# A change to a kernel

A Trainium2 kernel in raw Bass. Each change is traced through the code before it is run; then its result is given, and at the end why.

## The inputs

From the reference program:

~~~python
D_MODEL = 1024
BATCH = 1
SEQ = 512
DEPTH = 1
GLA_HEADS = 4
GLA_DK = 128
GLA_DV = 256
GLA_GATE_RANK = 16
GLA_GATE_NORM = 16.0
GLA_CHUNK = 64
SWA_HEADS = 16
SWA_KV_HEADS = 4
SWA_HEAD_DIM = 64
SWA_WINDOW = 128
SWA_BLOCK = 128
ROPE_THETA = 500000.0
ROPE_DIM = SWA_HEAD_DIM // 4
PEER_HEADS = 8
PEER_NKEYS = 128
PEER_EXPERTS = PEER_NKEYS * PEER_NKEYS
PEER_QDIM = 256
PEER_TOPK = 16
PEER_TOKEN_BLOCK = 128
NORM_EPS = 1e-6
GLA_KW = GLA_HEADS * GLA_DK
GLA_VW = GLA_HEADS * GLA_DV
SWA_QW = SWA_HEADS * SWA_HEAD_DIM
SWA_KVW = SWA_KV_HEADS * SWA_HEAD_DIM
IN_SPLITS = (GLA_KW, GLA_KW, GLA_VW, GLA_VW, GLA_GATE_RANK, SWA_QW, SWA_KVW, SWA_KVW, D_MODEL, D_MODEL)
IN_WIDTH = sum(IN_SPLITS)
IN_SPLIT_POINTS = tuple(int(v) for v in np.cumsum(IN_SPLITS)[:-1])
N_HEADS_A = 8
HEAD_DIM_A = 64
ROPE_DIM_A = HEAD_DIM_A // 4
NOPE_DIM_A = HEAD_DIM_A - ROPE_DIM_A
KV_RANK = 128
IDX_HEADS = 8
IDX_DIM = 32
IDX_ROPE_DIM = IDX_DIM // 4
TOPK_MAX = 256
N_HEADS_B = 8
def setup_inputs(seed=0):
    out = dict(first_inputs(seed))
    for name, value in second_inputs(seed + 1).items():
        if name != "x":
            out[name + "_2"] = value
    return out
def setup_inputs(seed=0):
    import zlib
    import numpy as np
    out = dict(_drawn_inputs(seed))
    spreads = {}
    factors = {'norm_mix_g': 3.385,
     'b_gk': 3.519,
     'gla_norm_g': 6.246,
     'q_norm_g': 8.0,
     'k_norm_g': 8.0,
     'attn_sinks': 64.0,
     'norm_ffn_g': 8.0,
     'w_peer_q': 3.375,
     'peer_sub_keys': 3.372,
     'peer_u': 3.667,
     'peer_v': 3.343,
     'g_mix_2': 3.458,
     'g_kv_2': 28.946,
     'g_out_a_2': 64.0,
     'g_out_b_2': 64.0,
     'g_ffn_2': 37.198}
    for name, (base, spread) in spreads.items():
        noise = np.random.default_rng([zlib.crc32(name.encode()), seed]).standard_normal(out[name].shape)
        drawn = base * np.exp(spread * noise) if base else spread * noise
        out[name] = jnp.asarray(drawn.astype(out[name].dtype))
    for name, factor in factors.items():
        out[name] = (out[name] * factor).astype(out[name].dtype)
    return out
~~~

## The kernel

This version passes the check below. Parts that the changes do not touch are left out, as marked.

~~~python
from contextlib import ExitStack
import numpy as np
import concourse.bass as bass
from concourse import mybir
F32 = mybir.dt.float32
F32R = mybir.dt.float32r
I32 = mybir.dt.int32
U32 = mybir.dt.uint32
ALU = mybir.AluOpType
ACT = mybir.ActivationFunctionType
AX = mybir.AxisListType
T, D = 512, 1024
NB = T // 128
NC = D // 128
EPS = 1e-6
NEG = -1e30
GONE = -3e38
# ... lines 18 to 21 left out
UNIT = 2048
def const_table():
    p = np.arange(128)
    cols, at = [], {}
    def add(name, a):
        a = np.asarray(a, np.float32).reshape(128, -1)
        at[name] = (sum(c.shape[1] for c in cols), a.shape[1])
# ... lines 29 to 31 left out
    same = (p[:, None] // 64) == (p[None, :] // 64)
# ... lines 33 to 37 left out
    add("causal", np.concatenate([np.zeros((128, 384)), np.where(p[None, :] <= p[:, None], 0, NEG)], 1))
    inv = (np.float32(THETA) ** (-np.arange(0, 16, 2, dtype=np.float32) / np.float32(16))).astype(np.float32)
    ang = np.arange(T, dtype=np.float32)[:, None] * inv[None, :]
    add("cos1", np.cos(ang).astype(np.float32).reshape(NB, 128, 8).transpose(1, 0, 2))
    add("sin1", np.sin(ang).astype(np.float32).reshape(NB, 128, 8).transpose(1, 0, 2))
    inv8 = (np.float32(THETA) ** (-np.arange(0, 8, 2, dtype=np.float32) / np.float32(8))).astype(np.float32)
# ... lines 44 to 50 stand in the diff
    return np.concatenate(cols, 1), at
class Tok:
    def __init__(self, sem=None, value=None):
        self.sem, self.value, self.used = sem, value, False
class Queue:
    def __init__(self, sem):
        self.sem, self.items, self.last, self.pending = sem, [], None, []
    def __call__(self, emit, *waits, chain=True):
        waits = [w for w in flat(waits) if w is not None]
        if chain and self.last is not None:
            waits.append(self.last)
# ... lines 62 to 65 left out
        tok = Tok(self.sem)
        self.items.append((emit, waits, tok))
        self.last = tok
        return tok
    def number(self):
        n = 0
        for _, _, tok in self.items:
            if tok.sem is self.sem and tok.used:
                n += 1
                tok.value = n
    def play(self, eng):
        seen = {}
        for emit, waits, tok in self.items:
            need = {}
            for w in waits:
                k = id(w.sem)
                if w.value > need.get(k, (None, 0))[1]:
                    need[k] = (w.sem, w.value)
# ... lines 84 to 88 left out
            if tok.sem is not self.sem:
                ins.then_inc(tok.sem, 16)
            elif tok.used:
                ins.then_inc(self.sem, 1)
def flat(x):
    for y in x:
        if isinstance(y, (list, tuple)):
# ... lines 96 to 102 stand in the diff
        ncst = sum(n for _, n in at.values())
        cst = ctx.enter_context(nc.sbuf_tensor("cst", [128, ncst], F32))
        Xt = ctx.enter_context(nc.sbuf_tensor("xres", [128, NB * D], F32))
        Hh = ctx.enter_context(nc.sbuf_tensor("ht_hi", [128, NC * T], F32R))
        Hl = ctx.enter_context(nc.sbuf_tensor("ht_lo", [128, NC * T], F32R))
        ring = ctx.enter_context(nc.sbuf_tensor("ring", [128, R * UNIT], F32))
        parts = ctx.enter_context(nc.sbuf_tensor("parts", [128, 2 * 2 * UNIT], F32R))
        SCR = 26632
        with nc.sbuf_tensor("scr_parts", [128, SCR], F32R) as scr_r:
            pass
        scr = ctx.enter_context(nc.sbuf_tensor("scr", [128, SCR], F32))
        PSt = ctx.enter_context(nc.psum_tensor("ps", [128, 8 * 512], F32))
        P = Queue(sem("s_pe"))
        A = Queue(sem("s_act"))
        V = Queue(sem("s_dve"))
        G = Queue(sem("s_pool"))
        S = Queue(sem("s_sp"))
        engines = [P, A, V, G]
        def c(name):
            o, n = at[name]
            return cst[:, o:o + n]
        X = Xt[:, :].rearrange("p (b d) -> p b d", b=NB)
        HTh = Hh[:, :].rearrange("p (c t) -> p c t", c=NC)
        HTl = Hl[:, :].rearrange("p (c t) -> p c t", c=NC)
        ident = c("ident")
        one = c("one")
        dma_count = {}
        def dma(s, dst, src, *waits):
            dma_count[id(s)] = dma_count.get(id(s), 0) + 16
            tok = Tok(s, dma_count[id(s)])
            waits = [w for w in flat(waits) if w is not None]
            for w in waits:
                w.used = True
            S.items.append((lambda e: e.dma_start(dst, src), waits, tok))
            return tok
        def barrier(*more):
            toks = [e.last for e in engines if e.last is not None] + [m for m in flat(more)]
            for e in engines:
                e.pending = e.pending + toks
            return toks
        def at_(o, n):
            assert o + n <= SCR
            return scr[:, o:o + n]
# ... lines 146 to 148 left out
        bank_free = [[] for _ in range(8)]
        bank_at = [0]
        held = set()
        def bank():
            while bank_at[0] % 8 in held:
                bank_at[0] += 1
            b = bank_at[0] % 8
            bank_at[0] += 1
            free = bank_free[b]
            bank_free[b] = []
            return b, PSt[:, b * 512:(b + 1) * 512], free
        slot_sem = [sem(f"s_slot{i}") for i in range(R)]
        slot_free = [[] for _ in range(R)]
        slot_open = [True] * R
        part_free = [[] for _ in range(2)]
# ... lines 164 to 169 left out
        def plan_cols(w, a, count, n=256, raw=False):
            for k in range(count):
                planned(NC * n, wcols(w, a + n * k, n), raw=raw)
        def load(m):
            i = m % R
            view = ring[:, i * UNIT:(i + 1) * UNIT]
            toks = [dma(slot_sem[i], dst(view), src, slot_free[i] if k == 0 else [])
# ... lines 177 to 179 left out
        def split(m):
            n, _, raw = plan[m]
            i, view, tl = loaded[m]
# ... lines 183 to 188 left out
            lo = parts[:, (2 * k + 1) * UNIT:(2 * k + 1) * UNIT + n]
# ... lines 190 to 223 left out
        def take_cols(n=256):
            k, (hi, lo), t = take()
            return k, (cview(hi, n), cview(lo, n)), t
        def evac_parts(hi, lo, src, *waits):
            t1 = A(lambda e: e.activation(hi, src, ACT.Copy), *waits, chain=False)
            t2 = V(lambda e: e.tensor_tensor(lo, src, hi.bitcast(F32), ALU.subtract), *waits, t1, chain=False)
# ... lines 230 to 234 left out
        s_x = [sem(f"s_x{b}") for b in range(NB)]
        def load_x(*waits):
            return [dma(s_x[b], X[:, b, :], inp["x"][0, b * 128:(b + 1) * 128, :], waits) for b in range(NB)]
        t_x = load_x()
        s_cst = sem("s_cst")
        t_cst = dma(s_cst, cst[:, :], inp["cst"])
        small_n = [0]
        def small(dst, src, *waits):
            small_n[0] += 1
            return dma(sem(f"s_small{small_n[0]}"), dst, src, *waits)
        def bcast(dst, row, *waits):
            return small(dst, row.partition_broadcast(128), *waits)
        P.pending += [t_cst]
        evac_i = [0]
        def evac(dst, src, *waits):
            evac_i[0] += 1
            if evac_i[0] % 2:
                return A(lambda e: e.activation(dst, src, ACT.Copy), *waits, chain=False)
            return V(lambda e: e.tensor_copy(dst, src), *waits, chain=False)
# ... lines 254 to 257 left out
        def transposes(src, dst, n, *waits, parted=False):
            toks = []
            for j0 in range(0, n, 4):
                k = min(4, n - j0)
                b, ps, free = bank()
                for j in range(j0, j0 + k):
                    t = P(lambda e, j=j, j0=j0, ps=ps: e.transpose(
                        ps[:, (j - j0) * 128:(j - j0 + 1) * 128], src(j), ident),
                        waits, free if j == j0 else [], chain=False)
                pv = ps[:, 0:k * 128].rearrange("p (k t) -> p k t", k=k)
                t = evac_parts(*dst(j0, k), pv, t) if parted else [evac(dst(j0, k), pv, t)]
                bank_free[b] = t
                toks += t
            return toks
        def matmuls(ps, pairs, *waits):
            n = len(pairs)
            for i, (l, r) in enumerate(pairs):
                t = P(lambda e, i=i, l=l, r=r: e.matmul(ps, l, r, start=(i == 0), stop=(i == n - 1)),
                      waits if i == 0 else [], chain=False)
            return t
        def norm_T(gain, shift, o, rows, t_gain, meanwhile=None):
# ... lines 279 to 318 left out
        def cols_major(wv, n0, th, tw):
            b, ps, free = bank()
            t = matmuls(ps, [x for cc in range(NC) for x in three(
                wv[0][:, cc, n0:n0 + 128], wv[1][:, cc, n0:n0 + 128], HTh[:, cc, :], HTl[:, cc, :])], th, tw, free)
            return b, ps, t
        def rows_major(wv, n, blk, th, tw):
            b, ps, free = bank()
            tk = slice(blk * 128, (blk + 1) * 128)
            t = matmuls(ps[:, 0:n], [x for cc in range(NC) for x in three(
                HTh[:, cc, tk], HTl[:, cc, tk], wv[0][:, cc, 0:n], wv[1][:, cc, 0:n])], th, tw, free)
            return b, ps, t
        def cview(v, n):
            return v[:, 0:NC * n].rearrange("p (c n) -> p c n", c=NC)
        def bc(ap, shape):
            return ap.broadcast_to(shape)
        def softmax_T(SS, H, L, PT, mrow, nrow, den, sink, es, logits, pt_free, fill):
            t_e, done = [], []
            def weights(g):
                hs = slice(4 * g, 4 * g + 4)
                t = V(lambda e: e.tensor_reduce(mrow[:, hs], SS[:, hs, :], AX.X, ALU.max), logits(g))
                if sink is not None:
                    t = V(lambda e: e.tensor_tensor(mrow[:, hs], mrow[:, hs], sink[:, hs], ALU.max))
                    V(lambda e: e.tensor_tensor(es[:, hs], sink[:, hs], mrow[:, hs], ALU.subtract))
                t = V(lambda e: e.tensor_scalar(nrow[:, hs], mrow[:, hs], -1.0, None, ALU.mult))
                for h in range(4 * g, 4 * g + 4):
                    t2 = A(lambda e, h=h: e.activation(SS[:, h, :], SS[:, h, :], ACT.Exp, bias=nrow[:, h:h + 1],
                                                       accum_out=den[:, h:h + 1]), t, chain=False)
                if sink is not None:
                    t2 = A(lambda e: e.activation(es[:, hs], es[:, hs], ACT.Exp), t)
                t_e.append(t2)
# ... lines 349 to 355 left out
            def turned(g, t):
                for kt in range(L // 128):
                    b, ps, free = bank()
                    for j in range(4):
                        t2 = P(lambda e, j=j, kt=kt, ps=ps: e.transpose(
                            ps[:, j * 128:(j + 1) * 128], SS[:, 4 * g + j, kt * 128:(kt + 1) * 128], ident), t,
                            free if j == 0 else [], chain=False)
                    bank_free[b] = [A(lambda e, kt=kt, ps=ps: e.activation(
                        PT[:, kt, 4 * g:4 * g + 4, :], ps.rearrange("p (k t) -> p k t", k=4), ACT.Copy), t2, pt_free,
                        chain=False)]
                    done.extend(bank_free[b])
# ... lines 367 to 399 left out
        w1, w2 = inp["w_in"], inp["w_in_2"]
# ... lines 401 to 431 left out
        def row(name):
            return inp[name] if len(inp[name].shape) == 1 else inp[name].rearrange("o d -> (o d)")
        t_g = bcast(at_(0, D), row("norm_mix_g"))
        def gla():
# ... lines 436 to 444 left out
            KE = at_(20480, 2048).rearrange("p (b n) -> p b n", b=NB)
# ... lines 446 to 589 left out
        th, OAT, bar, turn_a = gla()
# ... lines 591 to 629 left out
            def fill():
                next(rest, None)
# ... lines 632 to 690 left out
                def logits(g, n=n, L=L, SSv=SSv, k0=k0, before=before):
                    h0 = 4 * g
                    for par in range(2):
                        b, ps, free = bank()
                        for m in range(2):
                            h = h0 + par + 2 * m
                            t = matmuls(ps[:, m * L:(m + 1) * L],
                                        [(QT2[par * 64:par * 64 + 64, h // 2, n * 128:(n + 1) * 128],
                                          KT2[par * 64:par * 64 + 64, h // 4, k0:k0 + L])], free if m == 0 else [])
                        t = V(lambda e, ps=ps, h0=h0, par=par, L=L, SSv=SSv: e.scalar_tensor_tensor(
                            out=SSv[:, h0 + par:h0 + par + 3:2, :], in0=ps[:, 0:2 * L].rearrange("p (m k) -> p m k", m=2),
                            scalar=0.125, in1=bc(band[:, 256 - L:256].unsqueeze(1), [128, 2, L]),
                            op0=ALU.mult, op1=ALU.add), t, before, chain=False)
                        bank_free[b] = [t]
                    return t
# ... lines 706 to 726 left out
        def join(w1, th, MA, OBT):
            GT = at_(0, 4096).rearrange("p (c t) -> p c t", c=NC)
            MT = at_(4096, 4096).rearrange("p (c t) -> p c t", c=NC)
# ... lines 730 to 765 left out
        rows = join(w1, th, MA, OBT)
# ... lines 767 to 825 left out
        def peer(gain, shift, gate_row, rows, t_gain, keys, nq, aside, later):
# ... lines 827 to 861 left out
            OH = [parts_at(8192 + 2048 * r, 2048).rearrange("p (s q n) -> p s q n", s=4, q=4) for r in range(4)]
            HS = [at_(16384 + 512 * r, 512).rearrange("p (m q i) -> p m q i", m=2, q=2) for r in range(4)]
# ... lines 864 to 909 left out
            def top16(n, src, work, vals, idx, cost, *waits):
                for g in range(n):
                    V(lambda e, g=g: e.max(vals[:, g, 0:8], src[:, g, :]), waits if g == 0 else [], chain=(g == 0))
# ... lines 913 to 926 left out
            def choose():
                t_sc = [scores(tb) for tb in range(NB)]
                turned = None
                for tb in range(NB):
# ... lines 931 to 959 left out
                    for r, src in enumerate((IX[0], IX[1], GA.rearrange("p h k -> p (h k)"))):
                        turned = P(lambda e, r=r, src=src, ps=ps: e.transpose(ps[:, r * 128:(r + 1) * 128], src, ident),
# ... lines 962 to 968 left out
            def spread():
# ... lines 970 to 983 left out
                for u in range(17):
                    for k in range(8):
# ... lines 986 to 1003 left out
                        for m in range(2):
                            b, ps, free = bank()
                            pv = ps.rearrange("p (q s i) -> p q s i", q=2, s=2)
                            for q in range(2):
                                t2 = matmuls(pv[:, q, :, :], [(OH[r][:, 0, 2 * m + q, :], OH[r][:, 2:4, 2 * m + q, :])],
# ... lines 1009 to 1012 left out
                            t3 = A(lambda e, r=r, m=m, pv=pv: e.activation(HS[r][:, m, :, :], pv[:, :, 1, :], ACT.Copy),
# ... lines 1014 to 1042 left out
            while at_u < 2 * NU:
                if at_u == 2 * NU - 6:
                    for _ in aside:
                        pass
                    bar = [P.last, A.last, V.last, G.last, t_ms]
# ... lines 1048 to 1078 left out
            def down(u):
                i, (vh, vl), tw = take()
                vh, vl = [x.rearrange("p (j n) -> p j n", j=2) for x in (vh, vl)]
                for blk in range(NB):
                    for s in range(2):
                        b = 2 * blk + s
                        tk, sl = slice(blk * 128, (blk + 1) * 128), slice(s * 512, (s + 1) * 512)
                        pairs = [x for j in range(2) for x in three(
# ... lines 1087 to 1103 left out
            rows = [[] for _ in range(NB)]
            for blk in range(NB):
                for s in range(2):
                    b = 2 * blk + s
                    ps = PSt[:, b * 512:(b + 1) * 512]
                    xv = X[:, blk, s * 512:(s + 1) * 512]
# ... lines 1110 to 1119 left out
            return rows, after
        def keys1():
            i, v, tw = take()
            return i, (lambda j: v[:, j * 128:(j + 1) * 128]), tw
        def modulation1():
# ... lines 1125 to 1161 stand in the diff
            t_z = G(lambda e: e.memset(WUK, 0.0))
            t_z2 = G(lambda e: e.memset(KRP, 0.0))
            uk = inp["w_uk_2"].rearrange("(j r) n k -> r n j k", r=2)
            t_wuk = [small(WUK[r * 64 + 16:r * 64 + 64], uk[r], t_z) for r in range(2)]
            V(lambda e: e.tensor_copy(PF, POS), t_pos)
# ... lines 1167 to 1186 left out
            def rows_to(dst, n, toks):
                i, (hi, lo), tw = take()
                for blk in range(NB):
                    b, ps, t = rows_major((cview(hi, n), cview(lo, n)), n, blk, th, tw)
                    t = evac(dst[:, blk, :], ps[:, 0:n], t)
                    bank_free[b] = [t]
                    toks.append(t)
                part_free[i] = [P.last]
            rows_to(M2[:, :, 0:256], 256, t_m2)
            rows_to(M2[:, :, 256:448], 192, t_m2)
# ... lines 1197 to 1203 stand in the diff
                t_lat = V(lambda e, blk=blk: e.scalar_tensor_tensor(
                    out=LATN[:, blk, :], in0=M2[:, blk, 0:128], scalar=ssl[:, blk:blk + 1], in1=gkv, op0=ALU.mult,
                    op1=ALU.mult), t, t_gkv, chain=False)
            QAh = QA.rearrange("p b (h d) -> p b h d", h=8)
            IQh = M2[:, :, 144:400].rearrange("p b (h d) -> p b h d", h=8)
# ... lines 1209 to 1213 left out
            t_riq = rope(IQh[:, :, :, 0:4], IQh[:, :, :, 4:8], bc(ci.unsqueeze(2), [128, 4, 8, 4]),
                         bc(si.unsqueeze(2), [128, 4, 8, 4]), tmp4(128, "p (b h j) -> p b h j", b=4, h=8))
            rope(M2[:, :, 128:136], M2[:, :, 136:144], ca, sa, tmp4(32, "p (b j) -> p b j", b=4))
            rope(M2[:, :, 400:404], M2[:, :, 404:408], ci, si, tmp4(16, "p (b j) -> p b j", b=4))
            for r in range(2):
                V(lambda e, r=r: e.tensor_copy(KRP[:, :, 64 * r:64 * r + 16], M2[:, :, 128:144]), t_z2)
            for r in range(4):
                V(lambda e, r=r: e.tensor_copy(IKP[:, :, r, :], M2[:, :, 400:432]), chain=False)
# ... lines 1222 to 1387 stand in the diff
            for blk in range(NB):
                for s in range(2):
                    t = A(lambda e, blk=blk, s=s: e.activation(TB[:, 0, :], MIX[:, blk, 512 * s:512 * s + 512], ACT.Square,
                                                               accum_out=ssm[:, 2 * blk + s:2 * blk + s + 1]))
            t = rstd_of(ssm, 512, t)
            for blk in range(NB):
                for s in range(2):
                    mv = MIX[:, blk, 512 * s:512 * s + 512]
                    t_mx = V(lambda e, blk=blk, s=s, mv=mv: e.scalar_tensor_tensor(
                        out=mv, in0=mv, scalar=ssm[:, 2 * blk + s:2 * blk + s + 1], in1=go[:, 512 * s:512 * s + 512],
                        op0=ALU.mult, op1=ALU.mult), t, t_go, chain=False)
                t_mt = transposes(lambda j, blk=blk: MIX[:, blk, j * 128:(j + 1) * 128],
                                  lambda j0, k, blk=blk: MT[:, j0:j0 + k, blk * 128:(blk + 1) * 128], NC, t_mx)
            t_mt = [A.last, V.last]
            after = modulated(1, 8320, 10368, "g_ffn_2", bar, t_ms)
            rows = {}
            for s in range(4):
                i, v, tw = take()
                w = cview(v, 256)
                for blk in range(NB):
                    b, ps, free = bank()
                    t = matmuls(ps[:, 0:256], [(MT[:, cc, blk * 128:(blk + 1) * 128], w[:, cc, :]) for cc in range(NC)],
                                t_mt, tw, free)
# ... lines 1411 to 1417 stand in the diff
            return rows, after
        rows, (sh2, gs2, t_mod) = mixed(MIX, ga1, bar)
        def keys2():
            kd = at_(8192, 256)
            t = G(lambda e: e.memset(kd, 0.0))
# ... lines 1423 to 1426 left out
        rows, t_gf = peer(gs2, sh2, mod_d[5 * D:6 * D], rows, t_mod, keys2, 8, iter(()), final_gain)
# ... lines 1428 to 1432 left out
        for b in range(NB):
            t_n = V(lambda e, b=b: e.scalar_tensor_tensor(out=X[:, b, :], in0=X[:, b, :], scalar=ssf[:, b:b + 1], in1=gf,
                                                          op0=ALU.mult, op1=ALU.mult), t, t_gf, chain=False)
            finish.append(dma(sem(f"s_out{b}"), out[0, b * 128:(b + 1) * 128, :], X[:, b, :], t_n))
# ... lines 1437 to 1442 left out
        def _(e):
            S.play(e)
            for w in finish:
                e.wait_ge(w.sem, w.value)
        @block.scalar
        def _(e):
            A.play(e)
        @block.vector
        def _(e):
            V.play(e)
        @block.tensor
        def _(e):
            P.play(e)
        @block.gpsimd
        def _(e):
            G.play(e)
def _arrays(inputs):
    a = {k: np.asarray(v) for k, v in inputs.items()}
    table, at = const_table()
# ... lines 1462 to 1481 left out
         "g_out_a_2", "g_out_b_2", "w_out_2", "g_ffn_2", "w_peer_q_2", "peer_keys1_2", "peer_keys2_2", "peer_u_2",
         "peer_v_2", "g_final_2"]
def make(nc, sent, at, dbg=None):
    inp = {k: nc.dram_tensor(f"in_{k}", v.shape, mybir.dt.from_np(v.dtype), kind="ExternalInput").ap()
           for k, v in sent.items()}
# ... lines 1487 to 1494 stand in the diff
    sent, at = _arrays(inputs)
    nc = _bacc.Bacc("TRN2", target_bir_lowering=False, num_devices=1)
    make(nc, sent, at)
    r = _run(nc, [{f"in_{k}": v for k, v in sent.items()}], core_ids=[0])
    return r.results[0]["out_x"]
~~~

## The check

Each version is built for the chip and then run in the instruction-level simulator with its race detector on. The run must end, and the outputs must be finite and agree with the reference within bounds. A version can fail by a data race, a semaphore race, a deadlock, NaN or inf, wrong values, a read of memory that it has not written, or a refusal by the build. The simulator fills memory that was never written with NaN and refuses most reads of bytes that still belong to an earlier tile.

## Change 1, to the kernel above

~~~diff
--- before.py
+++ after.py
@@ -44,7 +44,7 @@
     add("inv", np.broadcast_to(np.concatenate([inv, inv8]), (128, 12)))
     r = p[:, None] % 64
     add("selA", np.concatenate([np.where(r < 8, 8.0, 0.0), np.where((r >= 8) & (r < 16), 8.0, 0.0)], 1))
-    h = np.arange(8)[None, :]
+    h = 2 * np.arange(4)[None, :] + p[:, None] // 64
     add("selBm", r == 8 + h)
     add("selBa", r == h)
     add("one", np.ones((128, 1)))
@@ -96,7 +96,7 @@
             yield from flat(y)
         else:
             yield y
-def build(nc, inp, out, at, gbuf, hbuf, mod_d, dbg=None):
+def build(nc, inp, out, at, gbuf, hbuf, xbuf, mod_d, dbg=None):
     with ExitStack() as ctx:
         def sem(name):
             return ctx.enter_context(nc.semaphore(name))
@@ -1125,37 +1125,47 @@
             return modulated(0, 4096, 6144, "g_mix_2", P.last, A.last, V.last, t_ms)
         rows, (sh1, gs1, t_mod) = peer(at_(12288, D), None, None, rows, t_gain, keys1, 16,
                                        modulation(22528, 26624, [e.last for e in engines]), modulation1)
+        s_xs = [sem(f"s_xs{b}") for b in range(NB)]
+        t_xs = [dma(s_xs[b], xbuf[b], X[:, b, :], rows[b]) for b in range(NB)]
         th = norm_T(gs1, sh1, 0, rows, t_mod)
         bar = barrier()
         ga1 = at_(SCR - 1024, D)
         t_ga1 = bcast(ga1, mod_d[2 * D:3 * D], bar, t_ms)
-        def sparse(w2, th, bar):
+        def mixers(w2, th, t_xs, bar):
             QA = at_(0, 2048).rearrange("p (b n) -> p b n", b=NB)
             KRP = at_(2048, 512).rearrange("p (b n) -> p b n", b=NB)
             IKP = at_(2560, 512).rearrange("p (b r n) -> p b r n", b=NB, r=4)
             RTMP = at_(3072, 1024)
             M2 = at_(8192, 1792).rearrange("p (b n) -> p b n", b=NB)
-            LATN = at_(9984, 512).rearrange("p (b n) -> p b n", b=NB)
-            LATT, KRT = at_(10496, 512), at_(11008, 512)
-            IQT = at_(11520, 1024).rearrange("p (j t) -> p j t", j=2)
-            IKT = at_(12544, 512)
-            QAT = at_(13056, 2048).rearrange("p (j t) -> p j t", j=4)
-            WUK = at_(15104, 512).rearrange("p (j r) -> p j r", j=4)
-            WUV = at_(15616, 512)
-            MIX = at_(16128, 4096).rearrange("p (b n) -> p b n", b=NB)
-            QL = at_(20224, 1024).rearrange("p (h t) -> p h t", h=8)
-            OL = QL
-            SCO, SCW = at_(21248, 512), at_(21760, 512)
-            RL = [at_(22928, 512), at_(23440, 512)]
-            AM = at_(23952, 512)
-            o = 24464
+            LATN = at_(10240, 512).rearrange("p (b n) -> p b n", b=NB)
+            LATT, KRT = at_(10752, 512), at_(11264, 512)
+            IQT = at_(11776, 1024).rearrange("p (j t) -> p j t", j=2)
+            IKT = at_(12800, 512)
+            QAT = at_(13312, 2048).rearrange("p (j t) -> p j t", j=4)
+            WUK = at_(15360, 512).rearrange("p (j r) -> p j r", j=4)
+            WUV = at_(15872, 512)
+            MIX = at_(16384, 4096).rearrange("p (b n) -> p b n", b=NB)
+            VB = MIX[:, :, 512:1024]
+            SCO = [None, at_(4096, 256), at_(4352, 384), at_(4736, 512)]
+            SCW = at_(5248, 512)
+            RL = [at_(5760, 512), at_(6272, 512)]
+            LF = at_(6784, 512).rearrange("p (b n) -> p b n", b=NB)
+            QL = [at_(20480 + 512 * k, 512).rearrange("p (h t) -> p h t", h=4) for k in range(2)]
+            B16 = at_(21504, 2048).rearrange("p (j k) -> p j k", j=4)
+            AM = [None, at_(23552, 256), at_(23808, 384), at_(24192, 512)]
+            QBT, KBT = [Xt[:, 2048 * k:2048 * k + 2048].rearrange("p (j t) -> p j t", j=4) for k in range(2)]
+            o = 24704
             gkv = at_(o, 128)
             ANG, KK, RR, RC = [at_(o + 128 + 48 * k, 48) for k in range(4)]
             SIN, COS = [at_(o + 320 + 48 * k, 48).rearrange("p (b j) -> p b j", b=NB) for k in range(2)]
             POS = at_(o + 416, 4).bitcast(I32)
             PF, ssl = at_(o + 420, 4), at_(o + 424, 4)
             IWS = at_(o + 428, 32).rearrange("p (b h) -> p b h", b=NB)
-            mrow, nrow, den, m8 = [at_(o + 460 + 8 * k, 8) for k in range(4)]
+            m8, fb = at_(o + 460, 8), at_(o + 468, 8)
+            FZ, FT = [at_(o + 476 + 32 * k, 32).rearrange("p (b h) -> p b h", b=NB) for k in range(2)]
+            mrow, nrow, den = [[at_(o + 540 + 12 * k + 4 * r, 4) for r in range(3)] for k in range(3)]
+            t_fb = bcast(fb, row("b_forget_2"), bar)
+            t_lf0 = G(lambda e: e.memset(LF, 0.0))
             t_gkv = bcast(gkv, row("g_kv_2"), bar)
             t_pos = small(POS, inp["positions_2"], bar)
             t_wuv = small(WUV, inp["w_uv_2"].rearrange("o r h d -> (o r) (h d)"), bar)
@@ -1197,7 +1207,7 @@
             for s in range(2):
                 rows_to(QA[:, :, 256 * s:256 * s + 256], 256, t_qa)
             for blk in range(NB):
-                t = A(lambda e, blk=blk: e.activation(SCO[:, 0:128], M2[:, blk, 0:128], ACT.Square,
+                t = A(lambda e, blk=blk: e.activation(SCW[:, 0:128], M2[:, blk, 0:128], ACT.Square,
                                                       accum_out=ssl[:, blk:blk + 1]), t_m2)
             t = rstd_of(ssl, 128, t)
             for blk in range(NB):
@@ -1222,166 +1232,198 @@
             t_iw = V(lambda e: e.tensor_scalar(IWS, M2[:, :, 432:440], 8.0 ** -0.5, None, ALU.mult))
             def by_block(j0, k, dst):
                 return dst.rearrange("p (b t) -> p b t", b=NB)[:, j0:j0 + k, :]
+            t_tr = []
+            for blk in range(NB):
+                t_tr += transposes(lambda j, blk=blk: M2[:, blk, 144 + j * 128:144 + (j + 1) * 128],
+                                   lambda j0, k, blk=blk: IQT[:, j0:j0 + k, blk * 128:(blk + 1) * 128], 2, t_riq)
+            t_tr += transposes(lambda j: IKP[:, j, :, :].rearrange("p r n -> p (r n)"),
+                               lambda j0, k: by_block(j0, k, IKT), 4, t_iw)
             for blk in range(NB):
                 transposes(lambda j, blk=blk: QA[:, blk, j * 128:(j + 1) * 128],
                            lambda j0, k, blk=blk: QAT[:, j0:j0 + k, blk * 128:(blk + 1) * 128], 4, t_rqa)
-                transposes(lambda j, blk=blk: M2[:, blk, 144 + j * 128:144 + (j + 1) * 128],
-                           lambda j0, k, blk=blk: IQT[:, j0:j0 + k, blk * 128:(blk + 1) * 128], 2, t_riq)
             transposes(lambda j: LATN[:, j, :], lambda j0, k: by_block(j0, k, LATT), 4, t_lat)
             transposes(lambda j: KRP[:, j, :], lambda j0, k: by_block(j0, k, KRT), 4, t_iw)
-            transposes(lambda j: IKP[:, j, :, :].rearrange("p r n -> p (r n)"), lambda j0, k: by_block(j0, k, IKT), 4, t_iw)
-            barrier(t_wuk, t_wuv)
-            def fill():
-                pass
-            before, pt_free = None, None
-            for n in range(NB):
-                L = 128 * (n + 1)
-                SS = at_(0, 8 * L).rearrange("p (h k) -> p h k", h=8)
-                PT = at_(4096, 8 * L).rearrange("p (k h q) -> p k h q", h=8, q=128)
-                tok = slice(n * 128, n * 128 + 128)
-                t_ql = []
-                for par in range(2):
-                    b, ps, free = bank()
-                    for m in range(4):
-                        t = matmuls(ps[:, m * 128:(m + 1) * 128],
-                                    [(WUK[par * 64:par * 64 + 64, m, :], QAT[par * 64:par * 64 + 64, m, tok])],
-                                    free if m == 0 else [])
-                    t = evac(QL[:, par:8:2, :], ps.rearrange("p (m q) -> p m q", m=4), t, pt_free)
-                    bank_free[b] = [t]
-                    t_ql.append(t)
-                if n == 0:
-                    am = c("causal")[:, 384:512]
-                    t_am = None
-                else:
-                    am = AM[:, 0:L]
-                    rl_free = [None, None]
-                    for h in range(8):
-                        b, ps, free = bank()
-                        lo = (h % 4) * 32
-                        t = matmuls(ps[:, 0:L], [(IQT[lo:lo + 32, h // 4, tok], IKT[lo:lo + 32, 0:L])], free)
-                        t = A(lambda e, h=h, ps=ps, L=L: e.activation(RL[h % 2][:, 0:L], ps[:, 0:L], ACT.Relu,
-                                                                      scale=32.0 ** -0.5), t, rl_free[h % 2], chain=False)
-                        bank_free[b] = [t]
-                        w = IWS[:, n, h:h + 1]
-                        if h == 0:
-                            t = V(lambda e, w=w, L=L: e.tensor_scalar(SCO[:, 0:L], RL[0][:, 0:L], w, None, ALU.mult), t)
-                        else:
-                            t = V(lambda e, w=w, h=h, L=L: e.scalar_tensor_tensor(
-                                out=SCO[:, 0:L], in0=RL[h % 2][:, 0:L], scalar=w, in1=SCO[:, 0:L], op0=ALU.mult, op1=ALU.add), t)
-                        rl_free[h % 2] = t
-                    V(lambda e, tok=tok: e.tensor_tensor(SCO[:, tok], SCO[:, tok], c("causal")[:, 384:512], ALU.add))
-                    for k in range(16):
-                        src = SCO if k == 0 else SCW
-                        V(lambda e, src=src, L=L: e.max(m8, src[:, 0:L]))
-                        V(lambda e, src=src, L=L: e.match_replace(SCW[:, 0:L], m8, src[:, 0:L], GONE))
-                    t_am = V(lambda e, L=L: e.tensor_scalar(AM[:, 0:L], SCW[:, 0:L], -2e38, NEG, ALU.is_gt, ALU.mult))
-                def logits(g, n=n, L=L, SS=SS, am=am, t_am=t_am, before=before, tok=tok, t_ql=t_ql):
-                    for h in range(4 * g, 4 * g + 4):
-                        lo = (h % 2) * 64
-                        b, ps, free = bank()
-                        t = matmuls(ps[:, 0:L], [(QL[:, h, :], LATT[:, 0:L]),
-                                                 (QAT[lo:lo + 64, h // 2, tok], KRT[lo:lo + 64, 0:L])], t_ql, free)
-                        t = V(lambda e, h=h, ps=ps, L=L, SS=SS, am=am: e.scalar_tensor_tensor(
-                            out=SS[:, h, :], in0=ps[:, 0:L], scalar=0.125, in1=am, op0=ALU.mult, op1=ALU.add),
-                            t, t_am, before, chain=False)
-                        bank_free[b] = [t]
-                    return t
-                t_pt, before = softmax_T(SS, 8, L, PT, mrow, nrow, den, None, None, logits, pt_free, fill)
-                t_ol = []
-                for hh in range(2):
-                    b, ps, free = bank()
-                    t = matmuls(ps.rearrange("p (h q) -> p h q", h=4),
-                                [(LATN[:, kt, :], PT[:, kt, 4 * hh:4 * hh + 4, :]) for kt in range(n + 1)], t_pt, free)
-                    t = evac(OL[:, 4 * hh:4 * hh + 4, :], ps.rearrange("p (h q) -> p h q", h=4), t)
-                    bank_free[b] = [t]
-                    t_ol.append(t)
-                b, ps, free = bank()
-                for h in range(8):
-                    t = matmuls(ps[:, h * 64:(h + 1) * 64], [(OL[:, h, :], WUV[:, h * 64:(h + 1) * 64])], t_ol, free)
-                t = evac(MIX[:, n, 0:512], ps, t)
-                bank_free[b] = [t]
-                pt_free = P.last
-            bar = barrier()
-            return M2, MIX, bar
-        M2, MIX, bar = sparse(w2, th, bar)
-        def forgetting(w2, th, M2, MIX, bar):
-            QBT, KBT = [at_(9984 + 2048 * k, 2048).rearrange("p (j t) -> p j t", j=4) for k in range(2)]
-            VB = at_(14080, 2048).rearrange("p (b n) -> p b n", b=NB)
-            B16 = at_(20224, 4096).rearrange("p (h k) -> p h k", h=8)
-            A16 = at_(24320, 512)
-            o = 24832
-            FZ, FT = at_(o, 32).rearrange("p (b h) -> p b h", b=NB), at_(o + 32, 32).rearrange("p (b h) -> p b h", b=NB)
-            fb, mrow, nrow, den = [at_(o + 64 + 8 * k, 8) for k in range(4)]
-            LF = at_(4096, 512).rearrange("p (b n) -> p b n", b=NB)
-            t_fb = bcast(fb, row("b_forget_2"), bar)
-            t_lf0 = G(lambda e: e.memset(LF, 0.0))
             V(lambda e: e.tensor_tensor(FZ, M2[:, :, 440:448], bc(fb.unsqueeze(1), [128, NB, 8]), ALU.add), t_fb)
             log_sigmoid(FZ, FT, LF[:, :, 0:8], V.last, t_lf0)
             V(lambda e: e.tensor_scalar(LF[:, :, 8:16], LF[:, :, 0:8], -1.0, None, ALU.mult))
             t_lf = V(lambda e: e.tensor_copy(LF[:, :, 64:80], LF[:, :, 0:16]))
+            rl_free = [None, None]
+            for n in range(1, NB):
+                L = 128 * (n + 1)
+                tok = slice(n * 128, n * 128 + 128)
+                for h in range(8):
+                    b, ps, free = bank()
+                    lo = (h % 4) * 32
+                    t = matmuls(ps[:, 0:L], [(IQT[lo:lo + 32, h // 4, tok], IKT[lo:lo + 32, 0:L])], t_tr, free)
+                    t = A(lambda e, h=h, ps=ps, L=L: e.activation(RL[h % 2][:, 0:L], ps[:, 0:L], ACT.Relu,
+                                                                  scale=32.0 ** -0.5), t, rl_free[h % 2], chain=False)
+                    bank_free[b] = [t]
+                    w = IWS[:, n, h:h + 1]
+                    if h == 0:
+                        t = V(lambda e, w=w, n=n, L=L: e.tensor_scalar(SCO[n], RL[0][:, 0:L], w, None, ALU.mult), t)
+                    else:
+                        t = V(lambda e, w=w, h=h, n=n, L=L: e.scalar_tensor_tensor(
+                            out=SCO[n], in0=RL[h % 2][:, 0:L], scalar=w, in1=SCO[n], op0=ALU.mult, op1=ALU.add), t)
+                    rl_free[h % 2] = t
+                V(lambda e, n=n, tok=tok: e.tensor_tensor(SCO[n][:, tok], SCO[n][:, tok], c("causal")[:, 384:512], ALU.add))
+            def choose():
+                for n in range(1, NB):
+                    L = 128 * (n + 1)
+                    for k in range(16):
+                        src = SCO[n] if k == 0 else SCW[:, 0:L]
+                        V(lambda e, src=src: e.max(m8, src))
+                        V(lambda e, src=src, L=L: e.match_replace(SCW[:, 0:L], m8, src, GONE))
+                        yield
+                    V(lambda e, n=n, L=L: e.tensor_scalar(AM[n], SCW[:, 0:L], -2e38, NEG, ALU.is_gt, ALU.mult))
+            choice = choose()
+            def best(k):
+                for _ in range(k):
+                    next(choice, None)
+            def kept(dst, src, *waits):
+                return A(lambda e: e.activation(dst, src, ACT.Copy), *waits, chain=False)
+            for dst in (QBT, KBT):
+                for s in range(2):
+                    i, v, tw = take_cols()
+                    best(8)
+                    for j in range(2):
+                        b, ps, t = cols_major(v, j * 128, th, tw)
+                        bank_free[b] = [kept(dst[:, 2 * s + j, :], ps, t, t_xs)]
+                    part_free[i] = [P.last]
+            for s in range(2):
+                i, v, tw = take_cols()
+                best(8)
+                for blk in range(NB):
+                    b, ps, t = rows_major(v, 256, blk, th, tw)
+                    bank_free[b] = [kept(VB[:, blk, 256 * s:256 * s + 256], ps[:, 0:256], t)]
+                part_free[i] = [P.last]
             b, ps, free = bank()
             for sb in range(NB):
                 t = P(lambda e, sb=sb, ps=ps: e.matmul(ps[:, sb * 128:512], LF[:, sb, :], c("uo")[:, 0:512 - sb * 128],
                                                       start=(sb == 0), stop=(sb == NB - 1), skip_group_check=True),
                       t_lf, free, chain=False)
+            best(49)
+            A16 = IQT[:, 0, :]
             V(lambda e, ps=ps: e.tensor_scalar(A16, ps, c("selA")[:, 0:1], c("selA")[:, 1:2], ALU.mult, ALU.add), t)
-            for h in range(8):
-                t_ab = V(lambda e, ps=ps, h=h: e.tensor_scalar(B16[:, h, :], ps, c("selBm")[:, h:h + 1], c("selBa")[:, h:h + 1],
-                                                               ALU.mult, ALU.add), chain=False)
+            for j in range(4):
+                t_ab = V(lambda e, ps=ps, j=j: e.tensor_scalar(B16[:, j, :], ps, c("selBm")[:, j:j + 1],
+                                                               c("selBa")[:, j:j + 1], ALU.mult, ALU.add), chain=False)
             bank_free[b] = [t_ab]
-            t_qk = []
-            for k, dst in enumerate((QBT, KBT)):
-                for s in range(2):
-                    i, v, tw = take_cols()
-                    for j in range(2):
-                        b, ps, t = cols_major(v, j * 128, th, tw)
-                        t = evac(dst[:, 2 * s + j, :], ps, t)
-                        bank_free[b] = [t]
-                        t_qk.append(t)
-                    part_free[i] = [P.last]
-            t_vb = []
-            for s in range(2):
-                i, v, tw = take_cols()
-                for blk in range(NB):
-                    b, ps, t = rows_major(v, 256, blk, th, tw)
-                    t = evac(VB[:, blk, 256 * s:256 * s + 256], ps[:, 0:256], t)
+            barrier(t_wuk, t_wuv)
+            SSs = [at_(0, 2048), at_(2048, 2048), at_(8192, 2048)]
+            PTs = [at_(4096, 2048), at_(6144, 2048)]
+            OL = [at_(12288 + 512 * k, 512).rearrange("p (h t) -> p h t", h=4) for k in range(2)]
+            steps = [(True, n, g) for n in range(NB) for g in range(2)]
+            steps += [(False, n, g) for n in reversed(range(NB)) for g in range(2)]
+            ss_free, pt_free, ql_free, ol_free = [None] * 3, [None] * 2, [None] * 2, [None] * 2
+            t_ql, t_e, t_pt, t_ol = {}, {}, {}, {}
+            def view(i):
+                _, n, g = steps[i]
+                L = 128 * (n + 1)
+                return (n, g, L, SSs[i % 3][:, 0:4 * L].rearrange("p (h k) -> p h k", h=4),
+                        PTs[i % 2][:, 0:4 * L].rearrange("p (k h q) -> p k h q", h=4, q=128))
+            def latent(i):
+                n, g, L, SS, PT = view(i)
+                t_ql[i] = []
+                for par in range(2):
+                    b, ps, free = bank()
+                    lo = 64 * par
+                    for k in range(2):
+                        m = 2 * g + k
+                        t = matmuls(ps[:, k * 128:(k + 1) * 128],
+                                    [(WUK[lo:lo + 64, m, :], QAT[lo:lo + 64, m, n * 128:(n + 1) * 128])],
+                                    free if k == 0 else [])
+                    t = evac(QL[i % 2][:, par:4:2, :], ps[:, 0:256].rearrange("p (h q) -> p h q", h=2), t, ql_free[i % 2])
                     bank_free[b] = [t]
-                    t_vb.append(t)
-                part_free[i] = [P.last]
-            def fill():
-                pass
-            before, pt_free = None, None
-            for n in range(NB):
-                L = 128 * (n + 1)
-                SS = at_(0, 8 * L).rearrange("p (h k) -> p h k", h=8)
-                PT = at_(4096, 8 * L).rearrange("p (k h q) -> p k h q", h=8, q=128)
+                    t_ql[i].append(t)
+            def weights(i):
+                n, g, L, SS, PT = view(i)
                 tok = slice(n * 128, n * 128 + 128)
-                def logits(g, n=n, L=L, SS=SS, before=before, tok=tok):
-                    for h in range(4 * g, 4 * g + 4):
-                        lo = (h % 2) * 64
-                        b, ps, free = bank()
-                        t = matmuls(ps[:, 0:L], [(QBT[lo:lo + 64, h // 2, tok], KBT[lo:lo + 64, h // 2, 0:L]),
-                                                 (A16[lo:lo + 64, tok], B16[lo:lo + 64, h, 0:L])], t_qk, t_ab, free)
-                        t = V(lambda e, h=h, ps=ps, L=L, SS=SS: e.scalar_tensor_tensor(
-                            out=SS[:, h, :], in0=ps[:, 0:L], scalar=0.125, in1=c("causal")[:, 512 - L:512], op0=ALU.mult,
-                            op1=ALU.add), t, before, chain=False)
-                        bank_free[b] = [t]
-                    return t
-                t_pt, before = softmax_T(SS, 8, L, PT, mrow, nrow, den, None, None, logits, pt_free, fill)
+                r = i % 3
+                for hh in range(4):
+                    h = 4 * g + hh
+                    lo = (h % 2) * 64
+                    b, ps, free = bank()
+                    if steps[i][0]:
+                        pairs = [(QL[i % 2][:, hh, :], LATT[:, 0:L]), (QAT[lo:lo + 64, h // 2, tok], KRT[lo:lo + 64, 0:L])]
+                        mask = AM[n] if n else c("causal")[:, 384:512]
+                        t = t_ql[i]
+                    else:
+                        pairs = [(QBT[lo:lo + 64, h // 2, tok], KBT[lo:lo + 64, h // 2, 0:L]),
+                                 (A16[lo:lo + 64, tok], B16[lo:lo + 64, h // 2, 0:L])]
+                        mask = c("causal")[:, 512 - L:512]
+                        t = None
+                    t = matmuls(ps[:, 0:L], pairs, t, free)
+                    t2 = V(lambda e, hh=hh, ps=ps, mask=mask: e.scalar_tensor_tensor(
+                        out=SS[:, hh, :], in0=ps[:, 0:L], scalar=0.125, in1=mask, op0=ALU.mult, op1=ALU.add),
+                        t, ss_free[r], chain=False)
+                    bank_free[b] = [t2]
+                if steps[i][0]:
+                    ql_free[i % 2] = t
+                V(lambda e: e.tensor_reduce(mrow[r], SS, AX.X, ALU.max))
+                t = V(lambda e: e.tensor_scalar(nrow[r], mrow[r], -1.0, None, ALU.mult))
+                for hh in range(4):
+                    t_e[i] = A(lambda e, hh=hh: e.activation(SS[:, hh, :], SS[:, hh, :], ACT.Exp, bias=nrow[r][:, hh:hh + 1],
+                                                             accum_out=den[r][:, hh:hh + 1]), t, chain=False)
+            def turned(i):
+                n, g, L, SS, PT = view(i)
+                r = i % 3
+                V(lambda e: e.reciprocal(den[r], den[r]), t_e[i])
+                t = V(lambda e: e.tensor_tensor(SS, SS, bc(den[r].unsqueeze(2), [128, 4, L]), ALU.mult))
+                t_pt[i] = []
+                for kt in range(n + 1):
+                    b, ps, free = bank()
+                    for hh in range(4):
+                        t2 = P(lambda e, hh=hh, kt=kt, ps=ps: e.transpose(
+                            ps[:, hh * 128:(hh + 1) * 128], SS[:, hh, kt * 128:(kt + 1) * 128], ident), t,
+                            free if hh == 0 else [], chain=False)
+                    t3 = kept(PT[:, kt, :, :], ps.rearrange("p (h q) -> p h q", h=4), t2, pt_free[i % 2])
+                    bank_free[b] = [t3]
+                    t_pt[i].append(t3)
+                ss_free[r] = t2
+            def values(i):
+                n, g, L, SS, PT = view(i)
                 b, ps, free = bank()
-                for h in range(8):
-                    t = matmuls(ps[:, h * 64:(h + 1) * 64],
-                                [(PT[:, kt, h, :], VB[:, kt, h * 64:(h + 1) * 64]) for kt in range(n + 1)],
-                                t_pt, t_vb, free)
-                t = evac(MIX[:, n, 512:1024], ps, t)
-                bank_free[b] = [t]
-                pt_free = P.last
-            bar = barrier()
-            return bar
-        bar = forgetting(w2, th, M2, MIX, bar)
+                if steps[i][0]:
+                    t = matmuls(ps.rearrange("p (h q) -> p h q", h=4),
+                                [(LATN[:, kt, :], PT[:, kt, :, :]) for kt in range(n + 1)], t_pt[i], free)
+                    t_ol[i] = evac(OL[i % 2], ps.rearrange("p (h q) -> p h q", h=4), t, ol_free[i % 2])
+                    bank_free[b] = [t_ol[i]]
+                else:
+                    for hh in range(4):
+                        h = 4 * g + hh
+                        t = matmuls(ps[:, hh * 64:(hh + 1) * 64],
+                                    [(PT[:, kt, hh, :], VB[:, kt, h * 64:(h + 1) * 64]) for kt in range(n + 1)],
+                                    t_pt[i], free if hh == 0 else [])
+                    bank_free[b] = [evac(MIX[:, n, 512 + 256 * g:768 + 256 * g], ps[:, 0:256], t)]
+                pt_free[i % 2] = t
+            def widened(i):
+                n, g, L, SS, PT = view(i)
+                b, ps, free = bank()
+                for hh in range(4):
+                    h = 4 * g + hh
+                    t = matmuls(ps[:, hh * 64:(hh + 1) * 64], [(OL[i % 2][:, hh, :], WUV[:, h * 64:(h + 1) * 64])],
+                                t_ol[i], free if hh == 0 else [])
+                ol_free[i % 2] = t
+                bank_free[b] = [evac(MIX[:, n, 256 * g:256 * g + 256], ps[:, 0:256], t)]
+            latent(0)
+            count = len(steps)
+            for i in range(count + 3):
+                if i < count:
+                    weights(i)
+                if i + 1 < count and steps[i + 1][0]:
+                    latent(i + 1)
+                if 0 <= i - 3 and steps[i - 3][0]:
+                    widened(i - 3)
+                if 0 <= i - 2 < count:
+                    values(i - 2)
+                if 0 <= i - 1 < count:
+                    turned(i - 1)
+            return MIX, barrier()
+        MIX, bar = mixers(w2, th, t_xs, bar)
         def mixed(MIX, ga1, bar):
-            go = at_(20224, D)
-            ssm = at_(21248, 8)
+            go = at_(21504, D)
+            ssm = at_(22528, 8)
+            t_x = [dma(s_x[b], X[:, b, :], xbuf[b], bar) for b in range(NB)]
             MT = at_(0, 4096).rearrange("p (c t) -> p c t", c=NC)
             TB = at_(4096, 1024).rearrange("p (k n) -> p k n", k=2)
             t_go = [bcast(go[:, 0:512], row("g_out_a_2"), bar), bcast(go[:, 512:1024], row("g_out_b_2"), bar)]
@@ -1411,7 +1453,7 @@
                     xv = X[:, blk, s * 256:(s + 1) * 256]
                     m = blk % 2
                     t = V(lambda e, ps=ps, s=s, m=m: e.tensor_tensor(TB[:, m, 0:256], ps[:, 0:256], ga1[:, s * 256:(s + 1) * 256], ALU.mult), t, t_ga1)
-                    V(lambda e, xv=xv, m=m: e.tensor_tensor(xv, xv, TB[:, m, 0:256], ALU.add))
+                    V(lambda e, xv=xv, m=m: e.tensor_tensor(xv, xv, TB[:, m, 0:256], ALU.add), t_x[blk])
                     bank_free[b] = [t]
                     rows[blk] = [V.last]
                 release(i, P.last)
@@ -1487,8 +1529,9 @@
     out = nc.dram_tensor("out_x", (1, T, D), F32, kind="ExternalOutput").ap()
     gbuf = nc.dram_tensor("gbuf", (32, 128, 16, 128), F32, kind="Internal").ap()
     hbuf = nc.dram_tensor("hbuf", (32, 128, 2048), F32, kind="Internal").ap()
+    xbuf = nc.dram_tensor("xbuf", (NB, 128, D), F32, kind="Internal").ap()
     mod_d = nc.dram_tensor("mod_d", (6 * D,), F32, kind="Internal").ap()
-    build(nc, inp, out, at, gbuf, hbuf, mod_d, dbg)
+    build(nc, inp, out, at, gbuf, hbuf, xbuf, mod_d, dbg)
 def kernel(**inputs):
     import concourse.bacc as _bacc
     from concourse.bass_utils import run_bass_kernel_spmd as _run
~~~

### Trace

1. Hunks in order.
- `selBm`/`selBa` go from [128,8] to [128,4], with `h = 2*arange(4) + p//64`.
- `build` and `make` gain the DRAM tensor `xbuf` (4,128,1024).
- Four semaphores `s_xs` are added, with DMAs that save `X` after `rows[b]`.
- `sparse` and `forgetting` merge into `mixers` with a new scratch map. `QBT`/`KBT` now sit in `Xt`, and `VB` inside `MIX`.
- The squares' junk output moves from `SCO` to `SCW`.
- Index scores run first, the top-k becomes a generator, and q/k/v projections are interleaved with it.
- Sixteen (mixer, block, head-group) steps form a pipeline with three `SSs`, two `PTs`, two `QL`, two `OL`.
- `mixed` reloads `X` on `s_x`, moves `go`/`ssm`, and the adds wait on `t_x[blk]`.

2. The selectors. `r` is [128,1] and `h` is [128,4], so `r == 8 + h` broadcasts to [128,4]. Partitions 0–63 of column j hold head 2j, and 64–127 hold head 2j+1. The reader takes `B16[lo:lo + 64, h // 2, 0:L]` with `lo = (h % 2) * 64`: head 5 reads partitions 64–127 of j=2, which is head 5. The packing agrees.

3. The scratch map, in floats.
- QA 0–2048, KRP to 2560, IKP to 3072, RTMP to 4096.
- SCO 4096/4352/4736 to 5248, SCW to 5760, RL to 6784, LF to 7296.
- M2 8192–9984, LATN 10240, LATT 10752, KRT 11264, IQT 11776–12800, IKT to 13312, QAT to 15360, WUK to 15872, WUV to 16384, MIX to 20480.
- QL to 21504, B16 to 23552, AM 23552/23808/24192 to 24704 = `o`.
- The small tiles end at o+576 = 25280; `ga1` starts at 25608.

Nothing simultaneously live meets in the first phase.

4. Second-phase overlays. `SSs` cover 0–4096 and 8192–10240 (QA, KRP, IKP, RTMP, M2); `PTs` cover 4096–8192 (SCO, SCW, RL, LF); `OL` covers 12288–13312 (IQT row 1 and IKT). Are all those dead? Their readers, among them the score matmuls, transposes, the LF matmuls and the choice, are all issued before `barrier(t_wuk, t_wuv)`, which puts every engine's last token on every engine. ScalarE and VectorE are strict FIFO and matmuls complete in program order, as the Trainium skill's TensorE page says, so the last token stands for its predecessors.

5. Does the choice finish before that barrier? The generator yields 16 times for each of n=1,2,3, 48 in all. `best(8)` runs four times in the q/k loops and twice in the v loop: 48. `best(49)` makes the 49th `next`, which emits `AM[3]` and ends. `AM[1]` is emitted at the 17th. All V operations there chain, so each `m8` is waited for, and lambdas bind `src`, `n` and `L`. All `SCO[n]` are written earlier in V's queue.

6. `A16 = IQT[:, 0, :]` overwrites an operand of the score matmuls. Its write waits on `t`, the last LF matmul, issued after every score matmul on PE. `best(49)` leaves `t` and `ps` alone and allocates no bank. `OL` starts at 12288, just where A16 ends.

7. Score loop, n=1, h=0: bank, matmul waiting on `t_tr` (all evacuations of IQT and IKT), A writes `RL[0]`, V writes `SCO[1]`, `rl_free[0]` is V's token. At h=2 A waits on it. The list carries into n=2. Closed.

8. Saving `X`. The DMAs wait on `rows[b]`, the tokens also given to `norm_T`; `w.used` is set. `QBT`/`KBT` are written with `kept(dst[:, 2 * s + j, :], ps, t, t_xs)`, so A waits for all four saves to reach 16. Could `norm_T` still be reading `X`? `bar = barrier()` follows it and A carries that pending wait. `norm_T`'s body is left out; the barrier covers it whatever engine reads.

9. Restoring. `dma(s_x[b], X[:, b, :], xbuf[b], bar)` waits on P and A last, so the final QBT/KBT matmul reads are over, and A itself had waited for the saves, ordering the DRAM write before the DRAM read. `dma_count` gives the next multiple of 16 on `s_x[b]`, one DMA at a time, after earlier work. The only shown X read-add waits on `t_x[blk]`.

10. `VB` inside `MIX`. Columns 512+64h of block kt hold V. Step (False,3,0) reads blocks 0–3, columns 512–768, then writes `MIX[:, 3, 512:768]` after its last matmul. Heads of g=1 use 768–1024. Later n=2 reads blocks 0–2 only. The reversed order makes overwriting safe down to n=0. Does `widened` intrude? It writes columns 0–512 only.

11. Pipeline, i=0: `latent(0)` fills QL[0] as heads par+2k, m=2g+k, so local head par+2k equals 4g+par+2k globally. `weights(0)` uses SSs[0], then `latent(1)` fills QL[1]. i=1: weights, latent(2) with `ql_free[0]` from weights(0), turned(0). i=2: values(0), turned(1). i=3: weights(3) reuses SSs[0] with `ss_free[0]` from turned(0), issued at i=1; widened(0), values(1), turned(2) writes PT[0] with `pt_free[0]` from values(0).

12. Middle, i=8: weights(8) is the first forgetting step, n=3; no latent; widened(5), values(6), turned(7). OL[0] in values(6) waits `ol_free[0]` from widened(4), issued at i=7. At i=10 widened(7) reads OL[1] from values(7) at i=9. Last, i=18: widened(15) is skipped as forgetting, values(16) is out of range, turned(17) too. values(15) ran at i=17. All steps finish.

13. Statistics rings. `nrow[r]` is rewritten in weights(i+3) by V after V's reciprocal waited on `t_e[i]`, so A has finished with it. `den[r]` is rewritten by A after waiting on V's later token. In-place `SS` passes V→A→V→P with a wait at each hand-over; closures are per call.

14. PSUM. Every `bank()` here is followed by a `bank_free[b]` entry before another call, and each first matmul waits on `free`. Several sequential groups share a bank in values, widened and latent, but none stays open while another starts, so cleared has_written bits harm nothing. Forgetting pairs keep one row offset `lo`, and neighbouring heads use different banks.

15. Deadlock: every wait names a token already created in emission order, and each queue plays in that order, so no cycle forms. The take order (q, q, k, k, v, v) matches the removed code's. Four more semaphores are added; the total is not visible, so it is not summed.

16. `mixed`: `go` 21504–22528 and `ssm` 22528 lie over dead B16, after `bar`; MT and TB lie at 0–5120, clear of MIX. `fb` and `LF` are loaded or zeroed after the first barrier and waited on by `t_fb` and `t_lf0`.

17. No fault was found. The riskiest access is Q/K in `Xt` over the saved residual, closed by `t_xs` on the writes and by `bar` on the reload. What remains uncertain lies in unseen helpers (`take`, `rstd_of`, `norm_T`). The forecast is that the version passes.

Verdict before the run: it passes the check (chance of passing: 88 in 100).

### Result

The version passed the check.

## Why change 1 passed

A near version failed with a data race:

~~~text
PsumBankConflict: PSUM bank conflict (core 0): PE WRITE(ps) and the earlier PE WRITE(ps) both use PSUM bank 7, partitions 0-31, and nothing orders them: the earlier instruction is PE instruction #10737 and engine PE is only synchronized with PE instructions through #10736. PSUM collision: two Tensor Engine matmuls from different row tiles (stationary operands at SBUF partitions 0 and 64, tiling mode 64x128) write the same PSUM bank quadrant (partitions 0-127 and 0-127) without ordering. The PE array runs different row tiles of one tiling mode concurrently; on trn2 this is NRT error 1004 (PSUM_COLLISION) at 4 or more fp32 columns per matmul and silently wrong sums at 1-2 columns.
[cut]
~~~

From that version to this one:

~~~diff
--- before.py
+++ after.py
@@ -1324,12 +1324,16 @@
             def latent(i):
                 n, g, L, SS, PT = view(i)
-                b, ps, free = bank()
-                for hh in range(4):
-                    m, lo = (4 * g + hh) // 2, hh % 2 * 64
-                    t = matmuls(ps[:, hh * 128:(hh + 1) * 128],
-                                [(WUK[lo:lo + 64, m, :], QAT[lo:lo + 64, m, n * 128:(n + 1) * 128])],
-                                free if hh == 0 else [])
-                t_ql[i] = evac(QL[i % 2], ps.rearrange("p (h q) -> p h q", h=4), t, ql_free[i % 2])
-                bank_free[b] = [t_ql[i]]
+                t_ql[i] = []
+                for par in range(2):
+                    b, ps, free = bank()
+                    lo = 64 * par
+                    for k in range(2):
+                        m = 2 * g + k
+                        t = matmuls(ps[:, k * 128:(k + 1) * 128],
+                                    [(WUK[lo:lo + 64, m, :], QAT[lo:lo + 64, m, n * 128:(n + 1) * 128])],
+                                    free if k == 0 else [])
+                    t = evac(QL[i % 2][:, par:4:2, :], ps[:, 0:256].rearrange("p (h q) -> p h q", h=2), t, ql_free[i % 2])
+                    bank_free[b] = [t]
+                    t_ql[i].append(t)
             def weights(i):
                 n, g, L, SS, PT = view(i)
~~~

The easiest place to break was `latent(i)`. Its stationary operand `WUK[lo:lo + 64, m, :]` covers 64 partitions, so heads of even and odd parity sit in different row tiles, at SBUF partitions 0 and 64. The rule, stated by the message and by the skill's PSUM page, is that two TensorE writes from different row tiles must not hit one PSUM bank at the same time.

The near version took one `bank()` and looped `for hh in range(4)` with `hh % 2 * 64`, so consecutive matmuls alternated between the two row tiles in one bank. The message names exactly that: two PE writes to bank 7, stationary operands at partitions 0 and 64, mode 64x128, PE synchronized only through #10736, one short of the earlier write #10737. Disjoint columns did not help.

The passing version has `for par in range(2):` with its own `b, ps, free = bank()` and a fixed `lo = 64 * par`, so both matmuls of a bank use one row tile. `t_ql[i]` then collects two evacuations, and `weights` waits on both. In `weights`, each head also takes its own bank, and its 64-partition operands use one `lo`; the `QL` operand of a latent step spans all 128 partitions and so is in another tiling mode. A later reuse of a bank waits for its evacuation through `free`.

On a chip. No chip run of this version is shown, and a pass in the simulator leaves that open.

The trace in hindsight. The forecast was right, but the risk that the near run shows was barely examined. Step 14 covers banks through has_written bits and says "neighbouring heads use different banks" of the forgetting pairs; it never asks whether row tiles 0 and 64 share a bank in `latent`. Step 11 recounts the head mapping of `latent` correctly without seeing why `par` has its own bank.

Step 7 says "At h=2 A waits on it", which holds: `rl_free[0]` is V's h=0 token.

Step 9 says "The only shown X read-add waits on `t_x[blk]`": this holds, since the final `scalar_tensor_tensor` on `X[:, b, :]` also reads X but only multiplies, and it comes later.

The steps on `norm_T`, `take` and `rstd_of` rest on left-out lines; the pass settles those doubts for the simulator.

To carry over. When matmuls on 64-partition operands are regrouped, list for each PSUM bank the start partitions of the stationary operands written into it, and require that operands of one tiling mode use one row tile per bank quadrant unless a wait or an explicit drain separates them.
